# A change to a kernel

A Trainium2 kernel in raw Bass. Each change is traced through the code before it is run; then its result is given, and at the end why.

## The inputs

From the reference program:

~~~python
D_MODEL = 1024
BATCH = 1
SEQ = 1024
DEPTH = 1
CHUNK = 64
Q_BLOCK = 128
EPS = 1e-6
N_HEADS = 8
QK_NOPE = 64
QK_ROPE = 32
QK_HEAD = QK_NOPE + QK_ROPE
V_HEAD = 64
Q_LORA = 256
KV_LORA = 128
ROPE_THETA = 10000.0
ATTN_WIDTH = N_HEADS * V_HEAD
SSM_WIDTH = 256
SSM_GROUP = 16
SSM_GROUPS = SSM_WIDTH // SSM_GROUP
SSM_STATE = 64
DT_MIN = 1e-3
DT_MAX = 1e-1
CONV_WIDTH = 256
CONV_K = 31
MIX_WIDTH = ATTN_WIDTH + SSM_WIDTH + CONV_WIDTH
IN_SIZES = [Q_LORA, KV_LORA, QK_ROPE, SSM_WIDTH, CONV_WIDTH, CONV_WIDTH]
IN_PROJ = sum(IN_SIZES)
IN_SPLITS = [int(v) for v in np.cumsum(IN_SIZES)[:-1]]
N_EGROUPS = 4
EXP_PER_GROUP = 8
N_EXPERTS = N_EGROUPS * EXP_PER_GROUP
TOP_K = 2
D_FF_E = 512
MOE_BLOCK = 128
kernel_name = "hybrid_mla_s5_conformer_hmoe"
~~~

The reference program's inputs, by name, type and shape:

~~~text
x: float32 [1, 1024, 1024]
positions: int32 [1, 1024]
mix_norm: float32 [1, 1024]
w_in: float32 [1, 1024, 1184]
q_a_norm: float32 [1, 256]
w_uq: float32 [1, 256, 768]
kv_a_norm: float32 [1, 128]
w_ukv: float32 [1, 128, 1024]
q_norm: float32 [1, 96]
k_norm: float32 [1, 96]
ssm_lam_re: float32 [1, 16, 64]
ssm_lam_im: float32 [1, 16, 64]
ssm_b_re: float32 [1, 16, 64, 16]
ssm_b_im: float32 [1, 16, 64, 16]
ssm_c_re: float32 [1, 16, 16, 64]
ssm_c_im: float32 [1, 16, 16, 64]
ssm_d: float32 [1, 16, 16]
ssm_log_dt: float32 [1, 16]
ssm_w_glu: float32 [1, 256, 256]
conv_dw_w: float32 [1, 31, 256]
conv_dw_b: float32 [1, 256]
conv_ln_w: float32 [1, 256]
conv_ln_b: float32 [1, 256]
out_norm: float32 [1, 1024]
w_out: float32 [1, 1024, 1024]
ffn_norm: float32 [1, 1024]
w_grp: float32 [1, 1024, 4]
b_grp: float32 [1, 4]
w_exp: float32 [1, 1024, 32]
b_exp: float32 [1, 32]
w1: float32 [1, 32, 1024, 512]
w3: float32 [1, 32, 1024, 512]
w2: float32 [1, 32, 512, 1024]
~~~

## The kernel

This version passes the check below. Parts that the changes do not touch are left out, as marked.

~~~python
from contextlib import ExitStack
import numpy as np
import concourse.bass as bass
from concourse import mybir
ALU = mybir.AluOpType
ACT = mybir.ActivationFunctionType
F32 = mybir.dt.float32
F32R = mybir.dt.float32r
I32 = mybir.dt.int32
U32 = mybir.dt.uint32
AX = mybir.AxisListType.X
P = 128
# ... lines 13 to 22 left out
SKIP_ROW = float(1 << 20)
def build(nc, x, positions, mix_norm, w_in, q_a_norm, w_uq, kv_a_norm, w_ukv, q_norm, k_norm,
# ... lines 25 to 27 left out
    T, D = x.shape[1], x.shape[2]
# ... lines 29 to 35 left out
    G, S = lam_re.shape[1], lam_re.shape[2]
# ... lines 37 to 46 left out
    NBLK = NE + OVF
    FIRST_OV = 2
    NS = NE + FIRST_OV
    ROUTE = ((0, NT // 2), (NT // 2, NT))
# ... lines 51 to 57 left out
    with ExitStack() as ctx:
        def sb(name, shape, dt=F32):
            return ctx.enter_context(nc.sbuf_tensor(name, shape, dt))[tuple(slice(0, n) for n in shape)]
# ... lines 61 to 64 left out
        base = -(-nc.sbuf_base // 32) * 32
        arena = sb("arena", [P, WORDS])
        assert nc.sbuf_base == base + 4 * WORDS
# ... lines 68 to 78 left out
        def own(name, off, a, b, dt):
            t_ = nc.alloc_sbuf_tensor_at(name, [P, a * b], dt, offset=base + 4 * off)
# ... lines 81 to 140 left out
        yTh, yTl = own("yT_high", 0, 4, NT * P, F32R), own("yT_rest", YT0, 4, NT * P, F32R)
        wYh, wYl = own("wout_y_high", 18432, 4, D, F32R), own("wout_y_rest", 35904 + OC * D, 4, D, F32R)
        wOh, wOl = own("wout_o_high", 12288, OC, D, F32R), own("wout_o_rest", 35904, OC, D, F32R)
        oTh, oTl = own("oT_high", 23456, OC, NT * P, F32R), own("oT_rest", 27552, OC, NT * P, F32R)
        x2 = at(4096, NT, D)
        h2 = [at(32768, D), at(49216, D)]
        junk = at(48192, D)
        x2T = at(33792, KC, P)
        fnorm = at(34816, D)
        EW = KC * FF
        w13 = [[own(f"w{1 + 2 * k}_{b}", 12288 + 12288 * b + EW * k, KC, FF, F32) for k in range(2)] for b in range(2)]
        w2s = [own(f"w2_{b}", 12288 + 12288 * b + 2 * EW, FC, D, F32) for b in range(2)]
        M0 = 36864
        xg = [at(M0 + 1024 * b, D) for b in range(2)]
        ye = [at(M0 + 4096 + 1024 * b, D) for b in range(2)]
        he = at(M0 + 6144, FF)
        xgTh, xgTl = own("xgT_high", M0 + 2048, KC, P, F32R), own("xgT_rest", M0 + 3072, KC, P, F32R)
        heTh, heTl = own("heT_high", M0 + 7168, FC, P, F32R), own("heT_rest", M0 + 6656, FC, P, F32R)
        w13h = [own(f"w{1 + 2 * k}_high", EW * k, KC, FF, F32R) for k in range(2)]
        w13l = [[own(f"w{1 + 2 * k}_rest_{b}", 12288 + 12288 * b + EW * k, KC, FF, F32R) for k in range(2)] for b in range(2)]
        w2h = own("w2_high", 2 * EW, FC, D, F32R)
        w2h_last = w13h[0].rearrange("p c n -> p (c n)").rearrange("p (f d) -> p f d", f=FC)
        heTh_last, heTl_last = xgTh[:, 0:FC, :], xgTl[:, 0:FC, :]
        w2l = [own(f"w2_rest_{b}", 12288 + 12288 * b + 2 * EW, FC, D, F32R) for b in range(2)]
        sil = at(M0 + 8192, FF)
        R0, R1 = M0 + 6144, M0 + 10240
        ohg, expg = at(R0, NT, EG), at(R0 + 32, NT, EG)
        gm, rt, m1, m2, expe = (at(R0 + 64 + 8 * k, NT) for k in range(5))
        es, es2 = at(R0 + 128, NT, EPG), at(R0 + 192, NT, EPG)
        oh = [at(R0 + 256 + 64 * k, NT, EPG) for k in range(2)]
        sel = at(R0 + 384, NT, EG, EPG)
        work = at(R0 + 384, 2, NT, NE)
        picks = at(R0 + 896, 2, NT, NE)
        pick = [picks[:, k] for k in range(2)]
        both = at(R0 + 1408, NT, NE)
        prior = at(R0 + 1664, NT + 1, NE)
        nov, novend, one32 = (at(R0 + 1952 + NE * k, NE) for k in range(3))
        ovt = at(R1, OVF + 1, NE, parts=1)
        order_, nth, row, first = (at(R1 + 544 + 16 * k, 2, NT) for k in range(4))
        val = at(R1 + 608, 2, 2, NT)
        ovhot = at(R1 + 640, 2, NT, OVF)
        tabf = at(48320, NBLK + 2, 2)
        tabi = tabf.bitcast(I32)
        ovf = at(48840, OVF + 2, parts=1)
        rowhot = at(M0 + 4096, 2, NT, P)
        blkval = arena[:, M0 + 8704:M0 + 9728].rearrange("p (k i v e) -> p k i v e", k=2, i=NT, v=2)
        ovval = arena[:, M0 + 9728:M0 + 10240].rearrange("p (k i v o) -> p k i v o", k=2, i=NT, v=2)
        ident = sb("ident", [P, P])
        ones = sb("ones", [P, P])
# ... lines 190 to 196 stand in the diff
        eiota = sb("eiota", [P, NE])
        freq = sb("freq", [P, HR])
        rope = sb("rope", [P, 2, NT, RD])
        dwc = sb("dwc", [P, 2, TAPS + 1])
        normc = sb("normc", [P, 3 * KC + 4])
        wr = sb("wr", [P, KC, EG + NE])
        brow = sb("brow", [P, EG + NE])
        lg = rope.rearrange("p a i d -> p (a i d)")[:, 0:NT * (EG + NE)].rearrange("p (i e) -> p i e", i=NT)
        st = sb("st", [P, 128])
        qks = sb("qks", [P, 2, NT, H])
        halfpi = sb("halfpi", [P, 1])
        ROWS0 = S0 + 10240
        first_rows, later_rows = at(ROWS0, P, parts=2 * NPAIR + KC), at(ROWS0 + P, P, parts=2 * KC + 5)
        tap_rows, ldt = at(ROWS0 + 2 * P, CW, parts=TAPS), at(ROWS0 + 4 * P, NPAIR, 2)
        lamc, sc = at(YT0 + 1536, 3, NPAIR), at(YT0 + 1560, 20, NPAIR)
        Lp, Lv = at(YT0 + 1720, 2, STEP + 1, NPAIR), at(YT0 + 1864, 2, STEP, NPAIR)
        dch = sb("dch", [2 * C, NPAIR])
        posi = sb("posi", [P, NT], I32)
        posf = sb("posf", [P, NT])
        gate = sb("gate", [P, 2, NT])
        am = sb("am", [P, 4, 3])
        idx = sb("idx", [P, 4, 2], I32)
        toki = sb("toki", [P, NT], I32)
        tokf = sb("tokf", [P, NT])
        ovi = sb("ovi", [1, OVF + 2], I32)
        dmask = sb("dmask", [2 * C, C])
        bns = sb("bns", [P, NT, 8])
        ohT = [at(OHT0 + P * b, P) for b in range(2)]
        psum = ctx.enter_context(nc.psum_tensor("psum", [P, 8, 512], F32))
        kpe_d = nc.dram_tensor("kpe_scratch", [T, RD], F32).ap()
        h2_d = nc.dram_tensor("h2_scratch", [T, D], F32).ap()
        orms_d = nc.dram_tensor("orms_scratch", [T, 1], F32).ap()
        x_s = x.rearrange("a (p i) d -> (a p) i d", i=NT)
        out_s = out.rearrange("a (p i) d -> (a p) i d", i=NT)
        h2_s = h2_d.rearrange("(p i) d -> p i d", i=NT)
        out_d = out.rearrange("a t d -> (a t) d")
        w1_e = w1[0].rearrange("e (p c) f -> e p c f", p=P)
        w3_e = w3[0].rearrange("e (p c) f -> e p c f", p=P)
        w2_e = w2[0].rearrange("e (p c) d -> e p c d", p=P)
        def sems(text):
            return [sem(n) for n in text.split()]
        consts_made, late_par_in, later_rows_in, row_par_in = sems("consts_made late_par_in later_rows_in row_par_in")
        win_ag_in, win_rest_in, x01_in, x23_in, x45_in, x67_in = sems("win_ag_in win_rest_in x01_in x23_in x45_in x67_in")
        x_squared, x_rms, x_normed, win_scaled, win_ag_scaled, first_rows_in, wproj_in = sems("x_squared x_rms x_normed win_scaled win_ag_scaled first_rows_in wproj_in")
        wproj_scaled, lo_filled, lo_drained, hi_filled = sems("wproj_scaled lo_filled lo_drained hi_filled")
        hi_drained, trig_ready, sin_or_square, phase_ready = sems("hi_drained trig_ready sin_or_square phase_ready")
        tables_made, ssm_w_ready, ssm_c_ready, hk_saved = sems("tables_made ssm_w_ready ssm_c_ready hk_saved")
        toep_in, scratch_out, scratch_in, upad_ready, ssm_x_ready = sems("toep_in scratch_out scratch_in upad_ready ssm_x_ready")
# ... lines 245 to 261 left out
        slots_ready, tab_filled, tab_ready, ov_slots = sems("slots_ready tab_filled tab_ready ov_slots")
# ... lines 263 to 265 left out
        idxg_copied, idxs_copied, rows_a_in, rows_b_in = sems("idxg_copied idxs_copied rows_a_in rows_b_in")
# ... lines 267 to 281 left out
        F_AG = lambda half, m: (NT + 4) * half + NT + m
        F_U = lambda i: 2 * NT + 8 + i
        F_LAT = lambda half, m: 3 * NT + 8 + 2 * m + half
# ... lines 285 to 307 left out
        def natural(view, half):
            return view.rearrange("p (j i) -> p i j", i=NT)[:, half * 4:half * 4 + 4, :]
        def make_heads_part(eng, link, settle, hd, b, a, rot):
            mult, buf = ALU.mult, (qn, kn)[a][b]
            r = qks[:, a, :, bass.ds(hd, 1)]
            if settle:
                settle()
            if a == 0:
                link(eng.tensor_tensor(buf, qraw[:, :, bass.ds(hd * QH, QH)], r.to_broadcast([P, NT, QH]), mult))
            else:
                link(eng.tensor_tensor(buf[:, :, 0:ND], kraw[:, :, bass.ds(hd * ND, ND)], r.to_broadcast([P, NT, ND]), mult))
                if settle:
                    settle()
                link(eng.tensor_tensor(buf[:, :, ND:QH], kpe, r.to_broadcast([P, NT, RD]), mult))
            link(eng.tensor_tensor(buf, buf, qkw[:, a, :].unsqueeze(1).to_broadcast([P, NT, QH]), mult))
# ... lines 323 to 327 left out
        def _(sp):
# ... lines 329 to 422 left out
            owner = [sp.value_load(ovi[0:1, k:k + 1], min_val=0, max_val=NE - 1) for k in range(FIRST_OV)]
            def ov_up(b):
                sp.wait_ge(a_filled, NE - 1 + b)
                sp.dma_start(w13[b][0], w1_e[owner[b]]).then_inc(W13_IN[b][0], 16)
                sp.wait_ge(b_filled, NE - 1 + b)
                sp.dma_start(w13[b][1], w3_e[owner[b]]).then_inc(W13_IN[b][1], 16)
            def ov_down(b):
                sp.wait_ge(y_filled, NE - 1 + b)
                sp.dma_start(w2s[b], w2_e[owner[b]]).then_inc(W2_IN[b], 16)
            ov_up(0)
            next_down(1, NE - 3)
            ov_up(1)
            ov_down(0)
            ov_down(1)
            def ov_loads(b, it):
                e = sp.value_load(ovi[0:1, bass.ds(2 * it + (FIRST_OV + b), 1)], min_val=0, max_val=NE - 1)
                sp.wait_ge(b_filled, 2 * it + (NS - 1 + b))
                sp.dma_start(w13[b][0], w1_e[e]).then_inc(W13_IN[b][0], 16)
                sp.dma_start(w13[b][1], w3_e[e]).then_inc(W13_IN[b][1], 16)
                sp.wait_ge(y_filled, 2 * it + (NS - 1 + b))
                sp.dma_start(w2s[b], w2_e[e]).then_inc(W2_IN[b], 16)
            n_ov = sp.value_load(ovi[0:1, OVF + 1:OVF + 2], min_val=0, max_val=OVF)
            with sp.If(n_ov > FIRST_OV):
                with sp.Fori(0, OVF // 2 - 1) as it:
                    ov_loads(0, it)
                    ov_loads(1, it)
            sp.wait_ge(Y_OUT[1], 8 * NS)
        @block.gpsimd
        def _(pool):
            seq = [0]
            def link(ins):
                seq[0] += 1
                ins.then_inc(pool_seq, 1)
                pool.wait_ge(pool_seq, seq[0])
            def settle():
                pool.sem_inc(pool_steps, 1)
            def rms(col_in, col_out, n, width, eps, what):
                link(pool.tensor_scalar(st[:, col_out:col_out + width], st[:, col_in:col_in + width],
                                        1.0 / n, eps, ALU.mult, ALU.add))
                pool.tensor_tensor(st[:, col_out:col_out + width], st[:, col_out:col_out + width],
                                   minus_half[:, 0:width], ALU.pow).then_inc(what, 1)
            pool.memset(minus_half[:, :], -0.5)
            pool.memset(halfpi[:, :], PI / 2)
            for k in range(HR):
                pool.memset(freq[:, k:k + 1], float(np.float32(10000.0 ** (-2.0 * k / RD))))
            for k in range(8):
                pool.memset(wrank[:, k:k + 1], 8.0 - k)
            pool.memset(ones[:, :], 1.0)
# ... lines 471 to 477 stand in the diff
            pool.affine_select(out=ident[:, :], in_=ident[:, :], compare_op=ALU.not_equal, fill=1.0,
                               base=0, pattern=[[-1, P]], channel_multiplier=1)
            link(pool.affine_select(out=before[:, :], in_=before[:, :], compare_op=ALU.is_gt, fill=0.0,
                                    base=0, pattern=[[1, P]], channel_multiplier=-1))
            pool.tensor_tensor(dmask[:, :], ident[0:2 * C, 0:C], ident[0:2 * C, C:2 * C], ALU.add).then_inc(consts_made, 1)
            pool.memset(toep, 0.0).then_inc(consts_made, 1)
            for i in range(NT):
                pool.wait_ge(x_squared, i + 1)
                rms(i, 8 + i, D, 1, EPS, x_rms)
            with nc.allow_non_contiguous_dma(reason="parameters of a few KiB"):
                for k, v in enumerate((ln_w, ln_b)):
                    pool.dma_start(lnwb[:, k, :], v[0].partition_broadcast(P)).then_inc(row_par_in, 16)
                for k, v in enumerate((q_norm, k_norm)):
                    pool.dma_start(qkw[:, k, :], v[0].partition_broadcast(P)).then_inc(row_par_in, 16)
                pool.dma_start(wr[:, :, 0:EG], w_grp[0].rearrange("(c p) n -> p c n", p=P)).then_inc(row_par_in, 16)
                pool.dma_start(wr[:, :, EG:EG + NE], w_exp[0].rearrange("(c p) n -> p c n", p=P)).then_inc(row_par_in, 16)
                pool.dma_start(brow[:, 0:EG], b_grp[0].partition_broadcast(P)).then_inc(row_par_in, 16)
                pool.dma_start(brow[:, EG:EG + NE], b_exp[0].partition_broadcast(P)).then_inc(row_par_in, 16)
            for half in range(2):
                for m in range(2):
                    pool.wait_ge(lo_drained, F_AG(half, 2 * m + 1) + 1)
                    v = natural(upad[:, m, TAPS - 1:PADW], half)
                    pool.tensor_tensor(v, v, natural(sigT[:, m, :], half), ALU.mult).then_inc(upad_ready, 1)
            pool.wait_ge(wproj_in, 16 * 3)
            pool.wait_ge(hi_drained, R_P2 + 1)
            for c in range(2):
                pool.tensor_scalar(wuq[:, c, :], wuq[:, c, :], normc[:, 2 * KC + c:2 * KC + c + 1], None, ALU.mult)
            pool.tensor_scalar(wukv, wukv, normc[:, 2 * KC + 2:2 * KC + 3], None, ALU.mult).then_inc(wproj_scaled, 1)
            pool.wait_ge(cq_sums_saved, 1)
            rms(16, 32, QL, NT, EPS, lat_rms)
            pool.wait_ge(lo_drained, F_SSQ + 1)
            rms(24, 40, KL, NT, EPS, lat_rms)
            def square_qk(i):
                pool.wait_ge(qk_saved, i + 1)
                if i >= 2:
                    pool.wait_ge(qk_summed, i - 1)
                kv = kraw[:, i, :].rearrange("p (h d) -> p h d", d=ND)
                pool.tensor_tensor(sqk[i % 2], kv, kv, ALU.mult).then_inc(qk_squared, 1)
            for i in range(2):
                square_qk(i)
            pool.wait_ge(ln_stats, 1)
            link(pool.tensor_scalar(st[:, 112:112 + NT], bns[:, :, 7], 1.0, LN_EPS, ALU.mult, ALU.add))
            pool.tensor_tensor(st[:, 112:112 + NT], st[:, 112:112 + NT], minus_half[:, 0:NT], ALU.pow).then_inc(ln_rstd, 1)
            for i in range(2, NT):
                square_qk(i)
            def square_y(src):
                pool.tensor_tensor(y_squares, src, src, ALU.mult).then_inc(mid_squared, 1)
            def scale_y(src, col, second):
                pool.wait_ge(mid_summed, 2 * second + 2)
                rms(col, col + 8, CW, NT, EPS, mid_rms)
                pool.wait_ge(mid_rms, second + 1)
                pool.tensor_tensor(src, src, st[:, col + 8:col + 8 + NT].unsqueeze(2).to_broadcast([P, NT, CW]),
                                   ALU.mult).then_inc(mid_scaled, 1)
            pool.wait_ge(head0_made, 1)
            n = [0]
            def hlink(ins):
                n[0] += 1
                ins.then_inc(head_seq, 1)
                pool.wait_ge(head_seq, n[0])
            for h in range(1, H):
                if h >= 2:
                    pool.wait_ge(k_turned, 2 * h - 2)
                    pool.wait_ge(q_turned, 2 * h - 2)
                for a in range(2):
                    make_heads_part(pool, hlink, settle, h, h % 2, a, rot)
                pool.sem_inc(heads_made, 1)
                if h == 1:
                    pool.wait_ge(conv_act_done, 1)
                    square_y(ctok)
                if h == 2:
                    scale_y(ctok, 64, 0)
                if h == 3:
                    pool.wait_ge(hi_drained, R_GLU + 1)
                    link(pool.tensor_tensor(sout, sout, yssm, ALU.mult))
                    square_y(sout)
                if h == 5:
                    scale_y(sout, 48, 1)
            pool.wait_ge(row_par_in, 16 * 8)
            pool.wait_ge(hi_drained, R_P2 + 1)
            for c in range(KC):
                last = pool.tensor_scalar(wr[:, c, :], wr[:, c, :], normc[:, 2 * KC + 4 + c:2 * KC + 5 + c], None, ALU.mult)
            last.then_inc(wr_scaled, 1)
            pool.wait_ge(o_squared, NT)
            rms(80, 88, AW, NT, EPS, o_rms)
            for i in range(NT):
                pool.wait_ge(x2_squared, i + 1)
                rms(96 + i, 104 + i, D, 1, EPS, x2_rms)
            pool.wait_ge(out_filled, NT)
            for b in range(2):
                link(pool.memset(xg[b], 0.0))
# ... lines 568 to 582 stand in the diff
                settle()
                pool.indirect_dma_start(out=out_d, out_offset=bass.IndirectOffsetOnAxis(ap=idx[:, 2 + b, 0:1], axis=0),
                                        in_=ye[b], in_offset=None, bounds_check=T - 1, oob_is_err=False,
                                        compute_op=ALU.add).then_inc(Y_OUT[b], 16)
            settle()
            pool.indirect_dma_start(out=xg[0], out_offset=None, in_=h2_d,
                                    in_offset=bass.IndirectOffsetOnAxis(ap=tabi[:, 0, 0:1], axis=0),
                                    bounds_check=T - 1, oob_is_err=False).then_inc(ROWS_IN[0], 16)
            prepare(0, 0)
            pool.tensor_copy(idx[:, 0, :], tabi[:, 0, :]).then_inc(idxg_copied, 1)
            gather(1, 1)
            for e in range(2):
                pool.wait_ge(xgT_filled, e + 1)
                gather(e, e + 2)
            pool.wait_ge(out_stored, 16 * NT)
            def two_blocks(it):
                for b in range(2):
                    e = 2 * it + b
                    pool.wait_ge(xgT_filled, e + 1)
                    settle()
                    gather(b, e + 2)
                    if b == 1:
                        pool.wait_ge(Y_OUT[0], 16 * it)
                    elif not isinstance(it, int):
                        pool.wait_ge(Y_OUT[1], 16 * (it - 1))
                    settle()
                    prepare(1 - b, e - 1)
                    scatter(b, e - 2)
            two_blocks(1)
            pool.wait_ge(ov_table, 1)
            pool.wait_ge(ov_tab_ready, 1)
            with pool.Fori(2, NS // 2 - 1) as it:
                two_blocks(it)
            n_ov = pool.value_load(ovi[0:1, OVF + 1:OVF + 2], min_val=0, max_val=OVF)
            for e in range(NS - 2, NS + 2):
                b = e % 2
                if e < NS:
                    with pool.If(n_ov > FIRST_OV):
                        pool.wait_ge(xgT_filled, e + 1)
                        gather(b, e + 2)
                pool.wait_ge(Y_OUT[1 - b], 16 * ((e - 2 - b) // 2 + b))
                if e < NS + 1:
                    prepare(1 - b, e - 1)
                scatter(b, e - 2)
            def ov_rows(b, it, more=True):
                if more:
                    pool.wait_ge(xgT_filled, 2 * it + (NS + b + 1))
                    settle()
                    gather(b, 2 * it + (NS + b + 2))
                if more or b == 0:
                    prepare(1 - b, 2 * it + (NS + b + 1))
                scatter(b, 2 * it + (NS + b))
                pool.wait_ge(Y_OUT[b], 16 * it + 16 * (NS // 2 + 1))
                settle()
            with pool.If(n_ov > FIRST_OV):
                pool.wait_ge(Y_OUT[1], 8 * NS)
                prepare(0, NS)
                with pool.Fori(0, OVF // 2 - 2) as it:
                    ov_rows(0, it)
# ... lines 642 to 645 left out
        def _(act):
            seq = [0]
            def link(ins):
                seq[0] += 1
                ins.then_inc(act_seq, 1)
                act.wait_ge(act_seq, seq[0])
# ... lines 652 to 667 left out
            def save_ag(half, m):
                n = F_AG(half, 2 * m)
                act.wait_ge(lo_filled, n + 1)
                act.activation(natural(sigT[:, m, :], half), lo(n).rearrange("p (i j) -> p i j", i=4),
                               ACT.Sigmoid).then_inc(lo_drained, 1)
                act.wait_ge(lo_filled, n + 2)
                act.activation(natural(upad[:, m, TAPS - 1:PADW], half), lo(n + 1).rearrange("p (i j) -> p i j", i=4),
                               ACT.Copy).then_inc(lo_drained, 1)
            for half in range(2):
                i0 = 4 * half
                square_x(i0)
                for i in range(i0, i0 + 4):
                    if i + 1 < i0 + 4:
                        square_x(i + 1)
                    if half == 1:
# ... lines 683 to 685 left out
                if half == 0:
# ... lines 687 to 726 left out
            for m in range(3):
                dst = cqT[:, m, :] if m < 2 else ckvT
                for half in range(2):
                    n = F_LAT(half, m)
                    act.wait_ge(lo_filled, n + 1)
                    act.activation(natural(dst, half), lo(n).rearrange("p (i j) -> p i j", i=4), ACT.Copy).then_inc(lo_drained, 1)
# ... lines 733 to 790 left out
            def save_y_turned(k):
                c0 = 2 if k < 4 else 0
                act.wait_ge(y_turned, k + 1)
                act.activation(yT[:, c0:c0 + 2].rearrange("p c (k i) j -> p k i c j", k=4)[:, k % 4],
# ... lines 795 to 855 left out
            def gate_exponentials(part):
                i0, i1 = ROUTE[part]
                act.wait_ge(expg_in, part + 1)
                act.activation(expg[:, i0:i1], expg[:, i0:i1], ACT.Exp).then_inc(expg_done, 1)
                act.wait_ge(expe_in, part + 1)
                act.activation(expe[:, i0:i1], expe[:, i0:i1], ACT.Exp).then_inc(expe_done, 1)
# ... lines 862 to 884 left out
            def save_y(b, e):
                act.wait_ge(idxs_copied, e + 1)
                act.wait_ge(y_filled, e + 1)
                act.activation(ye[b][:, 0:512], psum[:, 5, :], ACT.Copy, scale=idx[:, 2 + b, 1:2].bitcast(F32)).then_inc(y_saved_a, 1)
            def high_w13(k, b, e, h, arrived, n):
# ... lines 890 to 893 left out
                c = slice(h * KC // 2, (h + 1) * KC // 2)
                act.activation(w13h[k][:, c, :], w13[b][k][:, c, :], ACT.Copy).then_inc(W13H_READY[k], 1)
            def high_w2(b, e, h, arrived, n):
# ... lines 897 to 900 left out
                c = slice(h * FC // 2, (h + 1) * FC // 2)
# ... lines 902 to 934 left out
            for c in (slice(0, FC // 2), slice(FC // 2, FC)):
# ... lines 936 to 939 left out
            act.wait_ge(idxs_copied, NS)
            act.wait_ge(y_filled, NS)
            act.activation(ye[1][:, 0:512], psum[:, 0, :], ACT.Copy, scale=idx[:, 3, 1:2].bitcast(F32)).then_inc(y_saved_a, 1)
# ... lines 943 to 961 left out
        def _(dve):
            seq = [0]
            def link(ins):
                seq[0] += 1
                ins.then_inc(dve_seq, 1)
                dve.wait_ge(dve_seq, seq[0])
            def tt(out_, a, b_, op):
                link(dve.tensor_tensor(out_, a, b_, op))
            def ts(out_, a, s1, s2, op0, op1=None):
                link(dve.tensor_scalar(out_, a, s1, s2, op0, *(() if op1 is None else (op1,))))
# ... lines 972 to 976 left out
            def scale_w_in(arrived, c0, c1, done):
                dve.wait_ge(arrived, 16)
                for c in range(KC):
                    dve.tensor_scalar(win[:, c, c0:c1], win[:, c, c0:c1], normc[:, c:c + 1], None, M_).then_inc(done, 1)
# ... lines 981 to 983 left out
            def exp_terms(first, last_):
                for k in range(first, last_ - 1, -1):
                    tt(v(1), v(1), v(0), M_)
                    ts(v(1), v(1), 1.0 / k, 1.0, M_, A_)
# ... lines 988 to 993 left out
            for h in range(2):
                ts(v(0)[h * S:(h + 1) * S, :], ldt[h * S:(h + 1) * S, :, h], 1.0 / 16, None, M_)
            ts(v(1), v(0), 1.0 / 9, 1.0, M_, A_)
# ... lines 997 to 1006 left out
            ts(v(3), v(2), -20.0, 1.0 / 16, ALU.max, M_)
            ts(v(4), v(3), 1.0 / 7, 1.0, M_, A_)
            for k in range(6, 1, -1):
                tt(v(4), v(4), v(3), M_)
                ts(v(4), v(4), 1.0 / k, 1.0, M_, A_)
# ... lines 1012 to 1014 left out
            def reduce_angle(x_, turns):
                ts(turns, x_, 1.0 / (2 * PI), ROUND, M_, A_)
                ts(turns, turns, ROUND, None, S_)
                stt(x_, turns, -TWO_PI_HI, x_, M_, A_)
                stt(x_, turns, -TWO_PI_LO, x_, M_, A_)
                ts(x_, x_, 3.1415925, -3.1415925, ALU.min, ALU.max)
# ... lines 1021 to 1029 left out
            ts(v(10), v(5), float(STEP), None, M_)
            reduce_angle(v(10), v(11))
            ts(v(10), v(10), 1.0 / (2 * PI), None, M_)
            ts(v(11), v(10), ROUND16, None, A_)
            ts(v(11), v(11), ROUND16, None, S_)
            tt(v(12), v(10), v(11), S_)
            dve.wait_ge(consts_made, 1)
            jb = iota_j[:, :].unsqueeze(1).to_broadcast([P, NPAIR, NJ])
            def wide(col):
                return col.unsqueeze(2).to_broadcast([P, NPAIR, NJ])
            tt(sinj, wide(v(11)), jb, M_)
            ts(cosj, sinj, ROUND, None, A_)
            ts(cosj, cosj, ROUND, None, S_)
# ... lines 1043 to 1045 left out
            ts(cosj, sinj, ROUND, None, A_)
            ts(cosj, cosj, ROUND, None, S_)
            tt(sinj, sinj, cosj, S_)
            ts(sinj, sinj, 0.5, -0.5, ALU.min, ALU.max)
# ... lines 1050 to 1055 left out
            tt(ang, posf[:, :].unsqueeze(2).to_broadcast([P, NT, HR]),
               freq[:, :].unsqueeze(1).to_broadcast([P, NT, HR]), M_)
# ... lines 1058 to 1063 left out
            ts(v(7), v(7), -2.0, None, M_)
# ... lines 1065 to 1068 left out
            ts(Lp[:, 0, 1, :], v(9), 1.0, None, A_)
            stt(Lp[:, 1, 1, :], v(4), 1.0, v(8), A_, M_)
            def lpow(k, n):
                a = [Lp[:, c, 1:1 + n, :] for c in range(2)]
                m = [Lp[:, c, k:k + 1, :].to_broadcast([P, n, NPAIR]) for c in range(2)]
# ... lines 1074 to 1086 left out
            ts(v(13), v(4), 1.0, None, A_)
# ... lines 1088 to 1111 left out
            cmul([Bb[:, k] for k in range(2)], [v(k).unsqueeze(2).to_broadcast([P, NPAIR, C]) for k in (18, 19)],
                 [Braw[:, k] for k in range(2)], T4[:, :, 0, :])
            cmul([W[:, k] for k in range(2)],
                 [Lv[:, k].rearrange("p t r -> p r t").unsqueeze(3).to_broadcast([P, NPAIR, STEP, C]) for k in range(2)],
                 [Bb[:, k].unsqueeze(2).to_broadcast([P, NPAIR, STEP, C]) for k in range(2)], T4)
# ... lines 1117 to 1124 left out
            Cb = [CTt[:, k].unsqueeze(2).to_broadcast([P, NPAIR, STEP + 1, C]) for k in range(2)]
            Lb = [Lp[:, k].rearrange("p t r -> p r t").unsqueeze(3).to_broadcast([P, NPAIR, STEP + 1, C]) for k in range(2)]
# ... lines 1127 to 1136 left out
            ts(rope[:, 1, :, 0:HR], rope[:, 1, :, HR:RD], -1.0, None, M_)
# ... lines 1138 to 1141 left out
            base, n = seq[0], 0
            for k in range(TAPS):
                for m in range(2):
                    if n >= 2:
                        dve.wait_ge(dve_seq, base + n - 1)
                    src = upad[:, m, k:k + T]
                    if k == 0:
                        ins = dve.tensor_scalar(cacc[:, m, :], src, dwc[:, m, 0:1], dwc[:, m, TAPS:TAPS + 1], M_, A_)
                    elif k < TAPS - 1:
                        ins = dve.scalar_tensor_tensor(cacc[:, m, :], src, dwc[:, m, k:k + 1], cacc[:, m, :], M_, A_)
                    else:
                        ins = dve.scalar_tensor_tensor(cperm[:, m].rearrange("p i j -> p j i"), src.rearrange("p (j i) -> p j i", i=NT),
# ... lines 1154 to 1161 left out
            tt(dd, dmask[:, :].unsqueeze(1).to_broadcast([2 * C, NPAIR, C]),
               dch[:, :].unsqueeze(2).to_broadcast([2 * C, NPAIR, C]), M_)
# ... lines 1164 to 1221 left out
            ts(qkw[:, 0, :], qkw[:, 0, :], SCALE, None, M_)
            for i in range(5, NT):
                sum_qk(i)
            tt(qks[:, 1], qks[:, 1], st[:, 120:120 + NT].unsqueeze(2).to_broadcast([P, NT, H]), A_)
            dve.sem_inc(qk_summed, 1)
            qk_f, qkr = qks.rearrange("p a i h -> p (a i h)"), at(14336 + 2816, 2 * NT * H)
            ts(qk_f, qk_f, 1.0 / QH, EPS, M_, A_)
# ... lines 1229 to 1233 left out
            ts(qk_f, qk_f, -0.5, 1.5, M_, A_)
# ... lines 1235 to 1238 left out
            def sum_y(k):
                col, i0 = (64, 48)[k // 2], 4 * (k % 2)
                dve.wait_ge(mid_squared, k // 2 + 1)
                dve.reduce_sum(st[:, col + i0:col + i0 + 4], y_squares[:, i0:i0 + 4, :], AX).then_inc(mid_summed, 1)
# ... lines 1243 to 1275 left out
            tt(ctok, ctok, lnwb[:, 0, :].unsqueeze(1).to_broadcast([P, NT, CW]), M_)
            for k in range(2):
                save_qT(0, k)
            tt(ctok, ctok, lnwb[:, 1, :].unsqueeze(1).to_broadcast([P, NT, CW]), A_)
# ... lines 1280 to 1333 left out
            def choose(part):
                i0, i1 = ROUTE[part]
                n_t = i1 - i0
                gl, el = lg[:, i0:i1, 0:EG], lg[:, i0:i1, EG:EG + NE].rearrange("p t (g k) -> p t g k", g=EG)
                og, eg, gmx, t_, a1, a2 = (v_[:, i0:i1] for v_ in (ohg, expg, gm, rt, m1, m2))
                e1, e2, h1, h2_, dif, sl = (v_[:, i0:i1] for v_ in (es, es2, oh[0], oh[1], expe, sel))
                def over(a, n_):
                    return a.unsqueeze(2).to_broadcast([P, n_t, n_])
                def first_max(hot, top, x_, n_):
                    link(dve.reduce_max(top, x_, AX))
                    tt(hot, x_, over(top, n_), ALU.is_equal)
                    tt(hot, hot, wrank[:, 8 - n_:8].unsqueeze(1).to_broadcast([P, n_t, n_]), M_)
                    link(dve.reduce_max(t_, hot, AX))
                    tt(hot, hot, over(t_, n_), ALU.is_equal)
                dve.wait_ge(lg_saved, i1)
                first_max(og, gmx, gl, EG)
                tt(eg, gl, over(gmx, EG), S_)
                dve.sem_inc(expg_in, 1)
                tt(sl, el, og.unsqueeze(3).to_broadcast([P, n_t, EG, EPG]), M_)
                link(dve.reduce_sum(e1, sl.rearrange("p t g k -> p t k g"), AX))
                first_max(h1, a1, e1, EPG)
                flat2 = "p t k -> p (t k)"
                stt(e2.rearrange(flat2), h1.rearrange(flat2), -1e30, e1.rearrange(flat2), M_, A_)
                first_max(h2_, a2, e2, EPG)
                tt(dif, a2, a1, S_)
                dve.sem_inc(expe_in, 1)
                for k in range(2):
                    tt(pick[k][:, i0:i1].rearrange("p t (g k) -> p t g k", g=EG), og.unsqueeze(3).to_broadcast([P, n_t, EG, EPG]),
                       (h1, h2_)[k].unsqueeze(2).to_broadcast([P, n_t, EG, EPG]), M_)
                tt(both[:, i0:i1], pick[0][:, i0:i1], pick[1][:, i0:i1], A_)
                dve.sem_inc(picks_ready, 1)
                if part == 0:
                    link(dve.memset(prior[:, 0, :], 0.0))
                for i in range(i0, i1):
                    tt(prior[:, i + 1, :], prior[:, i, :], both[:, i, :], A_)
                dve.sem_inc(picks_ready, 1)
                dve.wait_ge(expg_done, part + 1)
                link(dve.reduce_sum(t_, eg, AX))
                dve.wait_ge(expe_done, part + 1)
                ts(a1, dif, 1.0, None, A_)
                tt(t_, t_, a1, M_)
                link(dve.reciprocal(gate[:, 0, i0:i1], t_))
                tt(gate[:, 1, i0:i1], gate[:, 0, i0:i1], dif, M_)
            def place(part):
                i0, i1 = ROUTE[part]
                n_t = i1 - i0
                every = [P, 2, n_t, NE]
                pk, wk = picks[:, :, i0:i1], work[:, :, i0:i1]
                order, bk, rw, f0 = (v_[:, :, i0:i1] for v_ in (order_, nth, row, first))
                vt, vg = val[:, 0, :, i0:i1], val[:, 1, :, i0:i1]
                dve.wait_ge(ranks_filled, part + 1)
                tt(wk, pk, psum[:, RANK_BANK[part], 0:n_t * NE].rearrange("p (t e) -> p t e", e=NE).unsqueeze(1).to_broadcast(every), M_)
                dve.sem_inc(ranks_saved, 1)
                link(dve.reduce_sum(order, wk, AX))
                ts(bk, order, 63.5, 1.0 / P, S_, M_)
                ts(bk, bk, ROUND, None, A_)
                ts(bk, bk, ROUND, None, S_)
                stt(rw, bk, -float(P), order, M_, A_)
                ts(f0, bk, 0.0, None, ALU.is_equal)
                tt(vt, f0, tokf[:, i0:i1].unsqueeze(1).to_broadcast([P, 2, n_t]), M_)
                tt(vg, f0, gate[:, :, i0:i1], M_)
# ... lines 1395 to 1401 stand in the diff
                v_ = psum[:, bank, 0:2 * (c1 - c0)].rearrange("p (v b) -> p v b", v=2)
                ts(tabi[:, c0:c1, 0], v_[:, 0, :], SKIP_ROW, None, A_)
                link(dve.tensor_copy(tabf[:, c0:c1, 1], v_[:, 1, :]))
            ts(tokf[:, :], toki[:, :], -SKIP_ROW, None, A_)
            def rest_w13(k, b, e, halves=(0, 1)):
                for h in halves:
                    c = slice(h * KC // 2, (h + 1) * KC // 2)
                    dve.wait_ge(W13H_READY[k], 2 * e + (h + 1))
                    dve.tensor_tensor(w13l[b][k][:, c, :], w13[b][k][:, c, :], w13h[k][:, c, :].bitcast(F32),
                                      S_).then_inc(W13_SPLIT[k], 1)
            def normalize(i):
                dve.wait_ge(x2_rms, i + 1)
                if i >= 2:
                    dve.wait_ge(H2_OUT[i % 2], 16 * (i // 2))
                qc = "p (q c) -> p q c"
                dve.scalar_tensor_tensor(h2[i % 2].rearrange("p (c q) -> p q c", c=KC), x2[:, i, :].rearrange(qc, c=KC),
                                         st[:, 104 + i:105 + i], fnorm.rearrange(qc, c=KC), M_, M_).then_inc(h2_ready, 1)
            for i in range(NT):
                dve.wait_ge(out_filled, i + 1)
                xi = x2[:, i, :].rearrange("p (a n) -> p a n", a=2)
                if i == 0:
                    dve.wait_ge(y_out_saved, NT)
                dve.scalar_tensor_tensor(xi, out_bank(i), st[:, 120 + i:121 + i], xi, M_, A_).then_inc(x2_ready, 1)
                if i >= 1:
                    normalize(i - 1)
                    save_logits(i - 1)
                if i == ROUTE[0][1]:
                    choose(0)
                if i == ROUTE[0][1] + 1:
                    place(0)
            normalize(NT - 1)
            save_logits(NT - 1)
            choose(1)
            place(1)
            ts(nov, psum[:, 3, 0:NE], 63.5, 1.0 / P, A_, M_)
            ts(nov, nov, ROUND, None, A_)
            ts(nov, nov, ROUND + 1.0, 0.0, S_, ALU.max)
            dve.wait_ge(tab_filled, 2)
            save_table(0, NE, 1)
            dve.sem_inc(tab_ready, 1)
            def rest_heT(e):
                dve.wait_ge(heTh_saved, e + 1)
                dve.tensor_tensor(heTl.rearrange("p c n -> p (c n)"), psum[:, 2, :],
                                  heTh.rearrange("p c n -> p (c n)").bitcast(F32), S_).then_inc(heT_saved, 1)
            def rest_xgT(e):
                dve.wait_ge(xgTh_saved, e + 1)
                dve.tensor_tensor(xgTl.rearrange("p c n -> p (c n)"), psum[:, 3:5, :].rearrange("p k n -> p (k n)"),
                                  xgTh.rearrange("p c n -> p (c n)").bitcast(F32), S_).then_inc(xgT_saved, 1)
            def rest_w2(b, e):
                for h in range(2):
                    c = slice(h * FC // 2, (h + 1) * FC // 2)
                    dve.wait_ge(w2h_ready, 2 * e + (h + 1))
                    dve.tensor_tensor(w2l[b][:, c, :], w2s[b][:, c, :], w2h[:, c, :].bitcast(F32), S_).then_inc(w2_split, 1)
            def hidden(e):
# ... lines 1456 to 1460 left out
            def save_y(b, e):
                dve.wait_ge(idxs_copied, e + 1)
                dve.wait_ge(y_filled, e + 1)
                dve.tensor_scalar(ye[b][:, 512:D], psum[:, 6, :], idx[:, 2 + b, 1:2].bitcast(F32), None, M_).then_inc(y_saved_v, 1)
            dve.sem_inc(y_saved_v, 1)
            dve.wait_ge(idxs_copied, 1)
# ... lines 1467 to 1471 left out
            number = iota_j[0:1, 0:OVF + 1]
            whose = ovf[:, 0:OVF + 1]
            tt(ovt, novend[0:1, :].unsqueeze(1).to_broadcast([1, OVF + 1, NE]),
               number.unsqueeze(2).to_broadcast([1, OVF + 1, NE]), ALU.is_le)
            link(dve.reduce_sum(whose, ovt, AX))
            ts(whose, whose, float(NE - 1), None, ALU.min)
# ... lines 1478 to 1480 left out
            tt(work, picks, nov.unsqueeze(1).unsqueeze(1).to_broadcast([P, 2, NT, NE]), M_)
            link(dve.reduce_sum(order_, work, AX))
            tt(order_, order_, nth, A_)
            ts(first, nth, 0.0, None, ALU.is_gt)
            tt(order_, order_, first, M_)
            ts(order_, order_, 1.0, None, S_)
            number = iota_j[:, 0:OVF].unsqueeze(1).unsqueeze(1).to_broadcast([P, 2, NT, OVF])
            tt(ovhot, number, order_.unsqueeze(3).to_broadcast([P, 2, NT, OVF]), ALU.is_equal)
            tt(ovval[:, :, :, 0, :], ovhot, tokf[:, :].unsqueeze(1).unsqueeze(3).to_broadcast([P, 2, NT, OVF]), M_)
            tt(ovval[:, :, :, 1, :], ovhot, gate[:, :, :].unsqueeze(3).to_broadcast([P, 2, NT, OVF]), M_)
# ... lines 1491 to 1510 left out
            def rest_w2_last(h):
                c = slice(h * FC // 2, (h + 1) * FC // 2)
# ... lines 1513 to 1522 left out
            dve.wait_ge(idxs_copied, NS)
            dve.wait_ge(y_filled, NS)
            dve.tensor_scalar(ye[1][:, 512:D], psum[:, 1, :], idx[:, 3, 1:2].bitcast(F32), None, M_).then_inc(y_saved_v, 1)
# ... lines 1526 to 1540 left out
        def _(pe):
# ... lines 1542 to 1552 left out
            def project(n, half, c0):
                bank = lo(n)
                pe.wait_ge(lo_drained, F_XT(4 * half + 3, 1) + 1)
                for c in range(KC):
                    if n == F_AG(0, 0):
                        pe.wait_ge(win_ag_scaled, c + 1)
                    last = pe.matmul(bank, win[:, c, c0:c0 + P], hT[:, c, 4 * half:4 * half + 4, :].rearrange("p i j -> p (i j)"),
                                     start=(c == 0), stop=(c == KC - 1))
                last.then_inc(lo_filled, 1)
            def turn_x(half):
                for i in range(4 * half, 4 * half + 4):
# ... lines 1564 to 1581 left out
            for half in range(2):
                turn_x(half)
                if half == 1:
# ... lines 1585 to 1589 left out
                for m in range(2):
                    project(F_AG(half, 2 * m), half, G0 + m * P)
                    if half == 0 and m == 0:
                        turn_later_rows()
                    project(F_AG(half, 2 * m + 1), half, A0 + m * P)
# ... lines 1595 to 1620 left out
            def sum_cq(i0, i1):
                pe.wait_ge(lat_squared, 2)
                for i in range(i0, i1):
# ... lines 1624 to 1626 left out
            for m, c0 in enumerate((CQ0, CQ0 + P, CKV0)):
                for half in range(2):
                    project(F_LAT(half, m), half, c0)
                    if m == 2 and half == 0:
# ... lines 1631 to 1656 left out
            def turn(src, r):
                hi(r)
                for i in range(NT):
                    for c in range(2):
                        last = pe.transpose(psum[:, 4 + i // 2, (i % 2) * 256 + c * P:(i % 2) * 256 + (c + 1) * P], src(i, c), ident[:, :])
# ... lines 1662 to 1672 left out
            def within_step(half):
                for h in range(2):
                    for r in range(4 * half, 4 * half + 4):
                        pe.matmul(y_slot(h, r), U[:, 2 * r + h, :], toep[:, 2 * r + h, :], start=(r % 4 == 0), stop=False,
                                  skip_group_check=True)
            def across_steps(half):
                for r in range(4 * half, 4 * half + 4):
# ... lines 1680 to 1685 left out
            for half in range(2):
                within_step(half)
                across_steps(half)
# ... lines 1689 to 1705 left out
            def turn_y(k):
                src, second = (ctok, sout)[k // 4], k // 4
# ... lines 1708 to 1712 left out
                for i in range(2):
                    for c in range(2):
                        last = pe.transpose(psum[:, HEAD_BANK, i * 256 + c * P:i * 256 + (c + 1) * P],
                                            src[:, 2 * (k % 4) + i, c * P:(c + 1) * P], ident[:, :])
# ... lines 1717 to 1841 left out
            def ranks(part):
                i0, i1 = ROUTE[part]
                pe.wait_ge(picks_ready, 2 * part + 1)
                o = psum[:, RANK_BANK[part], 0:(i1 - i0) * NE]
                pe.matmul(o, before[:, :], both[:, i0:i1].rearrange("p t e -> p (t e)"), start=True, stop=False)
                pe.wait_ge(picks_ready, 2 * part + 2)
                last = pe.matmul(o, ones[:, :], prior[:, i0:i1].rearrange("p t e -> p (t e)"), start=False, stop=True)
# ... lines 1849 to 1851 left out
            def table(part):
                i0, i1 = ROUTE[part]
                for k in range(2):
                    pe.wait_ge(slots_ready, 2 * part + k + 1)
                    for i in range(i0, i1):
                        last = pe.matmul(psum[:, 1, 0:2 * NE], rowhot[:, k, i, :], blkval[:, k, i].rearrange("p v e -> p (v e)"),
                                         start=(i == 0 and k == 0), stop=(i == NT - 1 and k == 1))
                last.then_inc(tab_filled, 1)
            def overflow_table():
                pe.wait_ge(ov_slots, 1)
                for i in range(NT):
                    for k in range(2):
                        last = pe.matmul(psum[:, 7, 0:2 * OVF], rowhot[:, k, i, :], ovval[:, k, i].rearrange("p v o -> p (v o)"),
# ... lines 1865 to 1916 left out
            pe.wait_ge(tab_ready, 1)
# ... lines 1918 to 1983 left out
~~~

## The check

Each version is built for the chip and then run in the instruction-level simulator with its race detector on. The run must end, and the outputs must be finite and agree with the reference within bounds. A version can fail by a data race, a semaphore race, a deadlock, NaN or inf, wrong values, a read of memory that it has not written, or a refusal by the build. The simulator fills memory that was never written with NaN and refuses most reads of bytes that still belong to an earlier tile.

## Change 1, to the kernel above

~~~diff
--- before.py
+++ after.py
@@ -190,7 +190,6 @@
         minus_half = sb("minus_half", [P, NT * H])
         before = sb("before", [P, P])
         iota_j = sb("iota_j", [P, P])
-        slot_rank = sb("slot_rank", [P, P])
         lnwb = sb("lnwb", [P, 2, CW])
         qkw = sb("qkw", [P, 2, QH])
         wrank = sb("wrank", [P, 8])
@@ -471,7 +470,6 @@
             pool.memset(before[:, :], 1.0)
             pool.memset(upad[:, :, 0:TAPS - 1], 0.0)
             pool.iota(iota_j[:, :], [[1, P]], base=0, channel_multiplier=0, allow_small_or_imprecise_dtypes=True)
-            pool.iota(slot_rank[:, :], [[1, 16], [16, P // 16]], base=0, channel_multiplier=0, allow_small_or_imprecise_dtypes=True)
             pool.iota(eiota[:, :], [[1, NE]], base=0, channel_multiplier=0, allow_small_or_imprecise_dtypes=True)
             pool.iota(toki[:, :], [[1, NT]], base=0, channel_multiplier=NT)
             link(pool.memset(ident[:, :], 0.0))
@@ -568,15 +566,21 @@
             for b in range(2):
                 pool.wait_ge(H2_OUT[b], 8 * NT)
             pool.wait_ge(tab_ready, 1)
+            def rows_of(b, to, e):
+                if b == 0:
+                    return pool.tensor_copy(idx[:, to, :], tabi[:, bass.ds(e, 1), :].rearrange("p a k -> p (a k)"))
+                half = P // 2
+                pool.tensor_copy(idx[0:half, to, :], tabi[half:P, bass.ds(e, 1), :].rearrange("p a k -> p (a k)"))
+                return pool.tensor_copy(idx[half:P, to, :], tabi[0:half, bass.ds(e, 1), :].rearrange("p a k -> p (a k)"))
             def gather(b, e):
-                pool.tensor_copy(idx[:, b, :], tabi[:, bass.ds(e, 1), :].rearrange("p a k -> p (a k)")).then_inc(idxg_copied, 1)
+                rows_of(b, b, e).then_inc(idxg_copied, 1)
                 pool.wait_ge(idxg_copied, e + 1)
                 settle()
                 pool.indirect_dma_start(out=xg[b], out_offset=None, in_=h2_d,
                                         in_offset=bass.IndirectOffsetOnAxis(ap=idx[:, b, 0:1], axis=0),
                                         bounds_check=T - 1, oob_is_err=False).then_inc(ROWS_IN[b], 16)
             def prepare(b, e):
-                pool.tensor_copy(idx[:, 2 + b, :], tabi[:, bass.ds(e, 1), :].rearrange("p a k -> p (a k)")).then_inc(idxs_copied, 1)
+                rows_of(b, 2 + b, e).then_inc(idxs_copied, 1)
             def scatter(b, e):
                 pool.wait_ge(y_saved_a, e + 2)
                 pool.wait_ge(y_saved_v, e + 2)
@@ -1395,7 +1399,7 @@
                 for n in range(2):
                     tt(blkval[:, :, i0:i1, n, :], pk, val[:, n, :, i0:i1].unsqueeze(3).to_broadcast(every), M_)
                 for k in range(2):
-                    tt(rowhot[:, k, i0:i1, :], slot_rank[:, :].unsqueeze(1).to_broadcast([P, n_t, P]),
+                    tt(rowhot[:, k, i0:i1, :], iota_j[:, :].unsqueeze(1).to_broadcast([P, n_t, P]),
                        rw[:, k].unsqueeze(2).to_broadcast([P, n_t, P]), ALU.is_equal)
                     dve.sem_inc(slots_ready, 1)
             def save_table(c0, c1, bank):
~~~

### Trace

1. The diff, hunk by hunk.
 - The `[P, P]` tensor `slot_rank` loses its allocation; later `sb` tensors move down by 512 bytes per partition.
 - The Pool `iota` that filled `slot_rank` goes. It carried no increment.
 - A new helper `rows_of(b, to, e)` is added. For `b == 0` it is the old copy from `tabi[:, e, :]` to `idx[:, to, :]`. For `b == 1` it is two 64-partition copies that exchange the halves.
 - `gather` and `prepare` call the helper, and the returned instruction carries `idxg_copied` or `idxs_copied`.
 - `place` compares `rw` with `iota_j` instead of `slot_rank` when it builds `rowhot`.

2. Is `iota_j` complete, with the right contents, when `place` reads it? It is written by `pool.iota(iota_j[:, :], [[1, P]], ...)`, so each partition holds 0..127 along the free dimension. The `link(pool.memset(ident...))` and later links follow it, and DVE has long passed `dve.wait_ge(consts_made, 1)`. It has its own `sb` storage outside the arena, and the overflow code still reads it as plain numbers through `iota_j[0:1, 0:OVF + 1]`. Its shape and dtype suit the old broadcast `unsqueeze(1).to_broadcast([P, n_t, P])`. The operand is closed by `consts_made`.

3. Does the new order in a block lose a row? The old pattern `[[1, 16], [16, 8]]` gave column 8a+b the value a+16b: a permutation of 0..127. The new one is the identity, also a permutation. `rw` is `order - 128*bk`, between 0 and 127, so each chosen pair still hits exactly one column of `rowhot`. The table matmul then puts token and gate in table row `rw`. Empty rows keep sum 0, become `SKIP_ROW` (1048576) and exceed `bounds_check=T - 1`. The overflow table uses the same `rowhot`, so it is ordered in the same way. Only the place of a token in its block has changed.

4. Do gather and scatter of one block use the same half order? The order depends on the argument `b`, so each call's `b` must equal the parity of its block.
 - Start: the direct gather of block 0 uses `tabi[:, 0, 0:1]`, unswapped; `prepare(0, 0)` is unswapped. `gather(1, 1)` is swapped. The loop `gather(e, e + 2)` gives (0,2) and (1,3).
 - `two_blocks(1)`: e=2, b=0: `gather(0, 4)`, `prepare(1, 1)`, `scatter(0, 0)`. e=3, b=1: `gather(1, 5)`, `prepare(0, 2)`, `scatter(1, 1)`. Block 1 is gathered swapped and prepared swapped.
 - Middle, it=8: `gather(0, 18)`, `prepare(1, 15)`, `scatter(0, 14)`, then `gather(1, 19)`, `prepare(0, 16)`, `scatter(1, 15)`.
 - Tail: NS = 32+2 = 34. For e=32: `gather(0, 34)` if needed, `prepare(1, 31)`. e=33: `gather(1, 35)`, `prepare(0, 32)`. e=34: `prepare(1, 33)`; e=35: only `scatter(1, 33)`.
 - Overflow: `gather(b, 2*it+36+b)`, `prepare(1-b, 2*it+35+b)`, and `prepare(0, 34)`. Parity agrees in each.
 No mismatch.

5. Does the gate follow the row? The copies move both columns, `a k` = 2 words: index and gate. `save_y` on ACT and DVE scales by `idx[:, 2 + b, 1:2]`, per partition of `ye[b]`; the scatter takes `idx[:, 2 + b, 0:1]`. Row p of an odd block is table row (p+64) mod 128 in all three. The last saves use `idx[:, 3, 1:2]` for block 33, which is odd and swapped. Values agree.

6. Are the half copies legal? Both operands are SBUF, which Pool may access. The source is `[64, 1, 2]` rearranged to `[64, 2]`, the destination `[64, 2]`, both int32. Start partitions are 0 and 64, and partitions come from dim 0 alone, as the Trainium skill's SBUF page requires. The dynamic index `bass.ds(e, 1)` is on a free dimension, as before. Input and output start in different halves; the Trainium skill's GPSIMD page describes Pool instructions that read partitions a different core wrote, and states no bar on such a copy. It does not expressly grant it either, so a small doubt is left.

7. Does the single increment on the second copy cover the first? `rows_of(...).then_inc(idxg_copied, 1)` counts only the second. If the second could finish first, the indirect DMA might read stale `idx[0:64, b]`. The GPSIMD page says every core receives every instruction, each starts N+1 only after its share of N, and completion joins all eight cores with idle ones signalling too. Hence a completed second copy implies that every core ended its share of the first, whichever cores serve the halves. The page's warning concerns a Pool instruction that reads what another core wrote just before; the second copy reads `tabi` and writes the other half of `idx`, so it depends on nothing in the first. The DMA that reads `idx` stands behind `pool.wait_ge(idxg_copied, e + 1)`; ACT and DVE stand behind `idxs_copied`, and the scatter behind both `y_saved` waits. Closed.

8. Do the counts still hold? Each gather or prepare still increments once. Block 0 adds one to `idxg_copied`, `gather(1, 1)` brings 2 and waits for 2; `gather(0, 18)` waits for 19. `save_y` for e waits for `idxs_copied` e+1, from prepares 0..e. Nothing moved.

9. Does the first of the two copies overwrite something in use? For `idx[:, b]`, `gather(b, e + 2)` follows `pool.wait_ge(xgT_filled, e + 1)`; block e was filled from the gathered rows, so its DMA had finished with the indices. For `idx[:, 3]`, `prepare(1, e-1)` at it=8 (block 15) follows `pool.wait_ge(Y_OUT[1], 16 * (it - 1))` = 112, seven odd scatters, blocks 1 to 13. The scatter of 13 waited for both saves, so ACT and DVE were done with the slot too. Both copies are issued behind these waits.

10. Is the cross-partition read of `tabi` covered? Pool reads rows 64..127 for destination 0..63. `save_table(0, NE, 1)` writes all partitions before `dve.sem_inc(tab_ready, 1)`, and Pool waits for `tab_ready`; overflow entries are behind `pool.wait_ge(ov_tab_ready, 1)`, before block 34 or any index of 32 upwards is read. The writer was DVE, so no earlier Pool share is concerned.

11. Do skipped rows read unwritten bytes? `link(pool.memset(xg[b], 0.0))` fills both buffers on all partitions. A skipped row holds zeros or an older finite row, gets gate 0 and is not scattered. The positions of such rows change, not their safety.

12. Weighing: the removed tensor frees space, and no other printed line names `slot_rank`. The riskiest new access is the unsignalled first half copy to `idx[0:64, to]`; it is closed by the signalled second copy behind it in Pool order plus `pool.wait_ge(idxg_copied, e + 1)`. Remaining doubt lies in the half exchange across partitions on Pool. The forecast is a pass.

Verdict before the run: it passes the check (chance of passing: 84 in 100).

### Result

The version failed with a data race.

~~~text
RaceCondition: Serialization hazard (Pool instruction with Q7 core 4 reading SBUF partitions 64-79 then Pool instruction with Q7 core 0 reading SBUF partitions 64-79): the earlier instruction completes at semaphore $218 >= 16 and engine Pool has only waited for $218 >= 0 when the current instruction issues; two Q7 cores both reading, or both writing, the same 16 SBUF partitions at the same time can corrupt data and hang the Pool engine (seen on trn2 hardware). Make the Pool engine wait for the earlier instruction's completion before it issues the current one.
Earlier instruction:
I-777 :  PL DMACopy out=[dt.float32@arena_set+36864:[[50300, 128], [1, 1024]]] in=[dt.float32@h2_scratch_set:[[1024, 1024], [1, 1024]], dt.int32@arena_set+48320:[[50300, 128], [1, 1]], R[Pool_val_1023_775]] queue=qPoolDynamic mode=Copy oob_is_err=False cce_op=AluOpType.bypass single_packet=False ant_dge_precooked=False  update:S[rows_a_in]+=16
Current instruction:
I-780 :  PL TensorCopy out=[dt.int32@idx_set+2:[[8, 64], [1, 2]]] in=[dt.int32@arena_set+3267522:[[50300, 64], [1, 2]]] 
~~~

## Trying a fix

The message names two Pool instructions. I-777 is the direct gather of block 0: its index operand is `tabi[:, 0, 0:1]` (arena word 48320) on 128 partitions, so core 4 reads partitions 64-79, and it completes at `rows_a_in` >= 16. I-780 is the first half copy of `gather(1, 1)`: 3267522 = 64*50300 + 48322, the start of `tabi[64:128, 1, :]`. Cores count from the operand's start partition, so core 0 reads 64-79. Pool has waited for 0. The line `tabi[half:P, bass.ds(e, 1), :]` set it off. The second half copy's output `idx[half:P, to, :]` has the same slip for writes, beside full copies. The repair must keep every Pool operand starting at partition 0; waiting for each gather in `gather` and `prepare` would fetter them all. `save_table` on DVE can exchange the halves of odd columns once, for both tables.

~~~diff
--- before.py
+++ after.py
@@ -567,12 +567,6 @@
                 pool.wait_ge(H2_OUT[b], 8 * NT)
             pool.wait_ge(tab_ready, 1)
-            def rows_of(b, to, e):
-                if b == 0:
-                    return pool.tensor_copy(idx[:, to, :], tabi[:, bass.ds(e, 1), :].rearrange("p a k -> p (a k)"))
-                half = P // 2
-                pool.tensor_copy(idx[0:half, to, :], tabi[half:P, bass.ds(e, 1), :].rearrange("p a k -> p (a k)"))
-                return pool.tensor_copy(idx[half:P, to, :], tabi[0:half, bass.ds(e, 1), :].rearrange("p a k -> p (a k)"))
             def gather(b, e):
-                rows_of(b, b, e).then_inc(idxg_copied, 1)
+                pool.tensor_copy(idx[:, b, :], tabi[:, bass.ds(e, 1), :].rearrange("p a k -> p (a k)")).then_inc(idxg_copied, 1)
                 pool.wait_ge(idxg_copied, e + 1)
                 settle()
@@ -581,5 +575,5 @@
                                         bounds_check=T - 1, oob_is_err=False).then_inc(ROWS_IN[b], 16)
             def prepare(b, e):
-                rows_of(b, 2 + b, e).then_inc(idxs_copied, 1)
+                pool.tensor_copy(idx[:, 2 + b, :], tabi[:, bass.ds(e, 1), :].rearrange("p a k -> p (a k)")).then_inc(idxs_copied, 1)
             def scatter(b, e):
                 pool.wait_ge(y_saved_a, e + 2)
@@ -1404,7 +1398,12 @@
                     dve.sem_inc(slots_ready, 1)
             def save_table(c0, c1, bank):
-                v_ = psum[:, bank, 0:2 * (c1 - c0)].rearrange("p (v b) -> p v b", v=2)
-                ts(tabi[:, c0:c1, 0], v_[:, 0, :], SKIP_ROW, None, A_)
-                link(dve.tensor_copy(tabf[:, c0:c1, 1], v_[:, 1, :]))
+                v_ = psum[:, bank, 0:2 * (c1 - c0)].rearrange("p (v e b) -> p v e b", v=2, b=2)
+                ti = tabi[:, c0:c1, :].rearrange("p (e b) k -> p e b k", b=2)
+                tf = tabf[:, c0:c1, :].rearrange("p (e b) k -> p e b k", b=2)
+                half = P // 2
+                every, low, high = slice(0, P), slice(0, half), slice(half, P)
+                for b, to, src in ((0, every, every), (1, low, high), (1, high, low)):
+                    ts(ti[to, :, b, 0], v_[src, 0, :, b], SKIP_ROW, None, A_)
+                    link(dve.tensor_copy(tf[to, :, b, 1], v_[src, 1, :, b]))
             ts(tokf[:, :], toki[:, :], -SKIP_ROW, None, A_)
             def rest_w13(k, b, e, halves=(0, 1)):
~~~

Every printed Pool operand in the gathers and prepares now starts at partition 0, so each core keeps its own partitions. Index and gate of odd blocks are exchanged together before `tab_ready`, and each write is linked. NE is 32 and the span of `ovval` gives OVF 16, both even. The new risks are DVE reading PSUM at one half and writing SBUF at the other, and the left-out overflow call, which likely starts at NE. A pass is likely. Chance of passing: 86 in 100.

The patched version passed the check.

The run confirms that the race is gone with the exchange made on DVE; it was not run on a chip. The patch cures the fault and keeps the swapped odd blocks, giving up the Pool helper for four more DVE instructions per `save_table` call. "must keep every Pool operand" is too strong: waits would also serve. "before `tab_ready`" holds for `save_table(0, NE, 1)` only. The overflow call was guessed; no run tested the copies to `idx[half:P, to, :]` alone.

## Why change 1 failed

The deciding rule comes from the message: two Q7 cores must not both read, or both write, the same 16 partitions at once, unless Pool has waited for the earlier instruction's completion. Before the change the gathers and prepares used full-width operands from partition 0, so each core kept its own partitions and this rule asked for no wait between them. A chip is at risk too: the hazard is real on trn2 and can corrupt data and hang Pool.

The trace in hindsight. Step 6 met the place, "Input and output start in different halves", but left it at "a small doubt". Step 7 then closed it with "whichever cores serve the halves", testing only the two half copies against each other. For that pair the order holds, since cores 0 to 3 serve both in turn. It never set the first half copy against the full-width Pool work before it.

Step 10 is false where it says "The writer was DVE, so no earlier Pool share is concerned": the direct gather and two copies had just read `tabi` on Pool. Step 12 is false in the same way: it names the first half copy to `idx[0:64, to]` and calls it closed by a signal and a wait that both come after it, and so cannot hold it back from earlier Pool work.

Step 4 already listed the order: direct gather, `prepare(0, 0)`, then `gather(1, 1)`. No wait is printed between them; `settle()` only increments. Likely the second half copy would also conflict with the preceding full-width copy, both writing partitions 64-79 of `idx` (not run); the patched version removes both. The counts in steps 4, 8 and 9 recount correctly.

To carry over. When a Pool instruction's operand gets a new start partition, recompute which core serves each 16 partitions and compare it, reads with reads included, with every earlier Pool instruction or Pool-issued indirect DMA whose completion Pool has not yet waited for.
